# Expert weight ring deepened from four to eight slots, with gather and norm buffers re-placed and early loads reordered

A Trainium2 kernel in raw Bass, reviewed for correctness before it was run.

## The reference

~~~python
import jax
import jax.numpy as jnp
from jax import lax
import numpy as np
D_MODEL = 1024
BATCH = 1
SEQ = 1024
DEPTH = 1
DEC_BATCH = 1
DEC_SEQ = 64
PAST_LEN = 256
CHUNK = 64
HEAD_DIM = 64
N_FOX_HEADS = 8
N_SWA_HEADS = 8
N_SWA_KV = 2
SWA_GROUP = N_SWA_HEADS // N_SWA_KV
WINDOW = 128
WIN_CHUNKS = WINDOW // CHUNK
Q_BLOCK = 128
FOX_W = N_FOX_HEADS * HEAD_DIM
SWA_QW = N_SWA_HEADS * HEAD_DIM
SWA_KVW = N_SWA_KV * HEAD_DIM
MIX_W = FOX_W + SWA_QW
PROJ_W = 3 * FOX_W + N_FOX_HEADS + SWA_QW + 2 * SWA_KVW
N_GROUPS = 4
EXPERTS_PER_GROUP = 8
N_EXPERTS = N_GROUPS * EXPERTS_PER_GROUP
TOP_K = 2
D_EXPERT = 128
FORGET_BIAS = 4.0
EPS = 1e-6
SCALE = HEAD_DIM ** -0.5
F32 = jnp.float32
kernel_name = 'hybrid_fox_swa_hmoe_stream_step'
def rmsnorm(x, g):
    xf = x.astype(F32)
    y = xf * lax.rsqrt(jnp.mean(xf * xf, axis=-1, keepdims=True) + EPS)
    return y.astype(x.dtype) * g
def alibi_slopes(n):
    return jnp.asarray(2.0 ** (-8.0 * (np.arange(n, dtype=np.float32) + 1.0) / n), dtype=F32)
def project(x, g_norm, w_in, b_forget):
    b, s = x.shape[0], x.shape[1]
    h = rmsnorm(x, g_norm)
    p = jnp.einsum('bsd,dp->bsp', h, w_in)
    cuts = np.cumsum([FOX_W, FOX_W, FOX_W, N_FOX_HEADS, SWA_QW, SWA_KVW]).tolist()
    q_a, k_a, v_a, f_a, q_b, k_b, v_b = jnp.split(p, cuts, axis=-1)
    logf = jax.nn.log_sigmoid(f_a.astype(F32) + b_forget.astype(F32))
    return (q_a.reshape(b, s, N_FOX_HEADS, HEAD_DIM),
            k_a.reshape(b, s, N_FOX_HEADS, HEAD_DIM),
            v_a.reshape(b, s, N_FOX_HEADS, HEAD_DIM),
            logf,
            q_b.reshape(b, s, N_SWA_HEADS, HEAD_DIM),
            k_b.reshape(b, s, N_SWA_KV, HEAD_DIM),
            v_b.reshape(b, s, N_SWA_KV, HEAD_DIM))
def fox_prompt(q, k, v, logf):
    b, s, h, dh = q.shape
    nb = s // Q_BLOCK
    c_k = jnp.cumsum(logf, axis=1).transpose(0, 2, 1)
    qb = q.reshape(b, nb, Q_BLOCK, h, dh).transpose(1, 0, 2, 3, 4)
    cb = c_k.reshape(b, h, nb, Q_BLOCK).transpose(2, 0, 1, 3)
    kpos = jnp.arange(s)
    def block(args):
        qi, ci, i = args
        qpos = i * Q_BLOCK + jnp.arange(Q_BLOCK)
        sc = (jnp.einsum('bqhd,bkhd->bhqk', qi, k, preferred_element_type=F32) * SCALE
              + ci[..., None] - c_k[:, :, None, :])
        sc = jnp.where(kpos[None, :] <= qpos[:, None], sc, -jnp.inf)
        pr = jax.nn.softmax(sc, axis=-1)
        return jnp.einsum('bhqk,bkhd->bqhd', pr.astype(v.dtype), v)
    o = lax.map(block, (qb, cb, jnp.arange(nb)))
    return o.transpose(1, 0, 2, 3, 4).reshape(b, s, h, dh)
def fox_sample(q, k_new, v_new, logf_new, cache_k, cache_v, cache_logf):
    t = q.shape[1]
    p_len = cache_k.shape[1]
    k = jnp.concatenate([cache_k, k_new], axis=1)
    v = jnp.concatenate([cache_v, v_new], axis=1)
    c_k = jnp.cumsum(jnp.concatenate([cache_logf.astype(F32), logf_new], axis=1), axis=1).transpose(0, 2, 1)
    c_q = c_k[:, :, p_len:]
    sc = (jnp.einsum('bqhd,bkhd->bhqk', q, k, preferred_element_type=F32) * SCALE
          + c_q[..., None] - c_k[:, :, None, :])
    mask = jnp.arange(p_len + t)[None, :] <= (p_len + jnp.arange(t))[:, None]
    sc = jnp.where(mask, sc, -jnp.inf)
    pr = jax.nn.softmax(sc, axis=-1)
    return jnp.einsum('bhqk,bkhd->bqhd', pr.astype(v.dtype), v)
def sink_attention(q, k, v, bias, sinks):
    sc = jnp.einsum('...qhgd,...shd->...hgqs', q, k, preferred_element_type=F32) * SCALE + bias
    sink = sinks.astype(F32).reshape(N_SWA_KV, SWA_GROUP)[:, :, None]
    m = jnp.maximum(jnp.max(sc, axis=-1), sink)
    e = jnp.exp(sc - m[..., None])
    pr = e / (jnp.sum(e, axis=-1, keepdims=True) + jnp.exp(sink - m)[..., None])
    return jnp.einsum('...hgqs,...shd->...qhgd', pr.astype(v.dtype), v)
def swa_prompt(q, k, v, sinks):
    b, s = q.shape[0], q.shape[1]
    nc = s // CHUNK
    span = (WIN_CHUNKS + 1) * CHUNK
    qc = q.reshape(b, nc, CHUNK, N_SWA_KV, SWA_GROUP, HEAD_DIM)
    def windows(x):
        xc = x.reshape(b, nc, CHUNK, N_SWA_KV, HEAD_DIM)
        xp = jnp.pad(xc, ((0, 0), (WIN_CHUNKS, 0), (0, 0), (0, 0), (0, 0)))
        return jnp.concatenate([xp[:, j:j + nc] for j in range(WIN_CHUNKS + 1)], axis=2)
    kw, vw = windows(k), windows(v)
    qi = jnp.arange(CHUNK)
    kj = jnp.arange(span)
    dist = jnp.abs(qi[:, None] - (kj[None, :] - WIN_CHUNKS * CHUNK)).astype(F32)
    alibi = -alibi_slopes(N_SWA_HEADS).reshape(N_SWA_KV, SWA_GROUP, 1, 1) * dist
    valid = (jnp.arange(nc)[:, None] + kj[None, :] // CHUNK) >= WIN_CHUNKS
    bias = jnp.where(valid[:, None, None, None, :], alibi, -jnp.inf)
    o = sink_attention(qc, kw, vw, bias, sinks)
    return o.reshape(b, s, N_SWA_HEADS, HEAD_DIM)
def swa_sample(q, k_new, v_new, cache_k, cache_v, sinks):
    b, t = q.shape[0], q.shape[1]
    w = cache_k.shape[1]
    k = jnp.concatenate([cache_k, k_new], axis=1)
    v = jnp.concatenate([cache_v, v_new], axis=1)
    kpos = jnp.concatenate([jnp.arange(w) - w, jnp.arange(t)])
    dist = jnp.abs(jnp.arange(t)[:, None] - kpos[None, :]).astype(F32)
    bias = -alibi_slopes(N_SWA_HEADS).reshape(N_SWA_KV, SWA_GROUP, 1, 1) * dist
    o = sink_attention(q.reshape(b, t, N_SWA_KV, SWA_GROUP, HEAD_DIM), k, v, bias, sinks)
    return o.reshape(b, t, N_SWA_HEADS, HEAD_DIM)
def merge_heads(x, o_a, o_b, g_fox_out, g_swa_out, w_out):
    b, s = x.shape[0], x.shape[1]
    oa = rmsnorm(o_a.reshape(b, s, FOX_W), g_fox_out)
    ob = rmsnorm(o_b.reshape(b, s, SWA_QW), g_swa_out)
    return x + jnp.einsum('bsm,md->bsd', jnp.concatenate([oa, ob], axis=-1), w_out)
def hier_moe(h, w_rg, b_rg, w_re, b_re, w_gate, w_up, w_down):
    def per_row(hr):
        n = hr.shape[0]
        pg = jax.nn.softmax(jnp.einsum('sd,dg->sg', hr, w_rg, preferred_element_type=F32) + b_rg.astype(F32), axis=-1)
        g_idx = jnp.argmax(pg, axis=-1)
        p_grp = jnp.take_along_axis(pg, g_idx[:, None], axis=-1)
        le = (jnp.einsum('sd,de->se', hr, w_re, preferred_element_type=F32) + b_re.astype(F32)).reshape(n, N_GROUPS, EXPERTS_PER_GROUP)
        le = jnp.take_along_axis(le, g_idx[:, None, None], axis=1)[:, 0]
        w_top, i_top = lax.top_k(jax.nn.softmax(le, axis=-1), TOP_K)
        w_top = w_top / jnp.sum(w_top, axis=-1, keepdims=True) * p_grp
        e_idx = g_idx[:, None] * EXPERTS_PER_GROUP + i_top
        gate = jnp.sum(jax.nn.one_hot(e_idx, N_EXPERTS, dtype=F32) * w_top[..., None], axis=1)
        a = jnp.einsum('sd,edf->sef', hr, w_gate)
        u = jnp.einsum('sd,edf->sef', hr, w_up)
        hid = jax.nn.silu(a) * u * gate[..., None].astype(hr.dtype)
        return jnp.einsum('sef,efd->sd', hid, w_down)
    return lax.map(per_row, h)
def setup_inputs(seed: int = 0) -> dict:
    key = jax.random.key(seed)
    ks = jax.random.split(key, 24)
    nrm = jax.random.normal
    L = DEPTH
    return {
        'x_prompt': nrm(ks[0], (BATCH, SEQ, D_MODEL), F32),
        'x_sample': nrm(ks[1], (DEC_BATCH, DEC_SEQ, D_MODEL), F32),
        'cache_fox_k': nrm(ks[2], (L, DEC_BATCH, PAST_LEN, N_FOX_HEADS, HEAD_DIM), F32),
        'cache_fox_v': nrm(ks[3], (L, DEC_BATCH, PAST_LEN, N_FOX_HEADS, HEAD_DIM), F32),
        'cache_fox_logf': jax.nn.log_sigmoid(FORGET_BIAS + nrm(ks[4], (L, DEC_BATCH, PAST_LEN, N_FOX_HEADS), F32)),
        'cache_swa_k': nrm(ks[5], (L, DEC_BATCH, WINDOW, N_SWA_KV, HEAD_DIM), F32),
        'cache_swa_v': nrm(ks[6], (L, DEC_BATCH, WINDOW, N_SWA_KV, HEAD_DIM), F32),
        'g_mix_norm': 1.0 + 0.02 * nrm(ks[7], (L, D_MODEL), F32),
        'w_in': nrm(ks[8], (L, D_MODEL, PROJ_W), F32) * D_MODEL ** -0.5,
        'b_forget': FORGET_BIAS + 0.1 * nrm(ks[9], (L, N_FOX_HEADS), F32),
        'swa_sinks': 0.5 * nrm(ks[10], (L, N_SWA_HEADS), F32),
        'g_fox_out': 1.0 + 0.02 * nrm(ks[11], (L, FOX_W), F32),
        'g_swa_out': 1.0 + 0.02 * nrm(ks[12], (L, SWA_QW), F32),
        'w_out': nrm(ks[13], (L, MIX_W, D_MODEL), F32) * MIX_W ** -0.5,
        'g_ffn_norm': 1.0 + 0.02 * nrm(ks[14], (L, D_MODEL), F32),
        'w_router_group': nrm(ks[15], (L, D_MODEL, N_GROUPS), F32) * D_MODEL ** -0.5,
        'b_router_group': 0.01 * nrm(ks[16], (L, N_GROUPS), F32),
        'w_router_expert': nrm(ks[17], (L, D_MODEL, N_EXPERTS), F32) * D_MODEL ** -0.5,
        'b_router_expert': 0.01 * nrm(ks[18], (L, N_EXPERTS), F32),
        'w_gate': nrm(ks[19], (L, N_EXPERTS, D_MODEL, D_EXPERT), F32) * D_MODEL ** -0.5,
        'w_up': nrm(ks[20], (L, N_EXPERTS, D_MODEL, D_EXPERT), F32) * D_MODEL ** -0.5,
        'w_down': nrm(ks[21], (L, N_EXPERTS, D_EXPERT, D_MODEL), F32) * D_EXPERT ** -0.5,
        'g_final': 1.0 + 0.02 * nrm(ks[22], (D_MODEL,), F32),
    }
def reference(x_prompt, x_sample, cache_fox_k, cache_fox_v, cache_fox_logf, cache_swa_k, cache_swa_v,
              g_mix_norm, w_in, b_forget, swa_sinks, g_fox_out, g_swa_out, w_out, g_ffn_norm,
              w_router_group, b_router_group, w_router_expert, b_router_expert,
              w_gate, w_up, w_down, g_final):
    xp, xs = x_prompt, x_sample
    fk_p, fv_p, fl_p, sk_p, sv_p = [], [], [], [], []
    fk_s, fv_s, fl_s, sk_s, sv_s = [], [], [], [], []
    for l in range(DEPTH):
        moe_w = (w_router_group[l], b_router_group[l], w_router_expert[l], b_router_expert[l],
                 w_gate[l], w_up[l], w_down[l])
        q_a, k_a, v_a, lf, q_b, k_b, v_b = project(xp, g_mix_norm[l], w_in[l], b_forget[l])
        o_a = fox_prompt(q_a, k_a, v_a, lf)
        o_b = swa_prompt(q_b, k_b, v_b, swa_sinks[l])
        xp = merge_heads(xp, o_a, o_b, g_fox_out[l], g_swa_out[l], w_out[l])
        xp = xp + hier_moe(rmsnorm(xp, g_ffn_norm[l]), *moe_w)
        fk_p.append(k_a)
        fv_p.append(v_a)
        fl_p.append(lf)
        sk_p.append(k_b[:, -WINDOW:])
        sv_p.append(v_b[:, -WINDOW:])
        q_a, k_a, v_a, lf, q_b, k_b, v_b = project(xs, g_mix_norm[l], w_in[l], b_forget[l])
        o_a = fox_sample(q_a, k_a, v_a, lf, cache_fox_k[l], cache_fox_v[l], cache_fox_logf[l])
        o_b = swa_sample(q_b, k_b, v_b, cache_swa_k[l], cache_swa_v[l], swa_sinks[l])
        xs = merge_heads(xs, o_a, o_b, g_fox_out[l], g_swa_out[l], w_out[l])
        xs = xs + hier_moe(rmsnorm(xs, g_ffn_norm[l]), *moe_w)
        fk_s.append(k_a)
        fv_s.append(v_a)
        fl_s.append(lf)
        sk_s.append(k_b)
        sv_s.append(v_b)
    y_prompt = rmsnorm(xp, g_final)
    y_sample = rmsnorm(xs, g_final)
    fox_k_prompt = jnp.stack(fk_p, axis=0)
    fox_v_prompt = jnp.stack(fv_p, axis=0)
    fox_logf_prompt = jnp.stack(fl_p, axis=0)
    swa_k_prompt = jnp.stack(sk_p, axis=0)
    swa_v_prompt = jnp.stack(sv_p, axis=0)
    fox_k_sample = jnp.stack(fk_s, axis=0)
    fox_v_sample = jnp.stack(fv_s, axis=0)
    fox_logf_sample = jnp.stack(fl_s, axis=0)
    swa_k_sample = jnp.stack(sk_s, axis=0)
    swa_v_sample = jnp.stack(sv_s, axis=0)
    return (y_prompt, y_sample, fox_k_prompt, fox_v_prompt, fox_logf_prompt, swa_k_prompt, swa_v_prompt,
            fox_k_sample, fox_v_sample, fox_logf_sample, swa_k_sample, swa_v_sample)
_drawn_inputs = setup_inputs
def setup_inputs(seed=0):
    import zlib
    import numpy as np
    out = dict(_drawn_inputs(seed))
    spreads = {}
    factors = {'g_fox_out': 2.974,
     'b_router_group': 24.112,
     'b_router_expert': 5.239,
     'g_final': 7.943,
     'g_swa_out': 6.109,
     'g_ffn_norm': 4.204}
    for name, (base, spread) in spreads.items():
        noise = np.random.default_rng([zlib.crc32(name.encode()), seed]).standard_normal(out[name].shape)
        drawn = base * np.exp(spread * noise) if base else spread * noise
        out[name] = jnp.asarray(drawn.astype(out[name].dtype))
    for name, factor in factors.items():
        out[name] = (out[name] * factor).astype(out[name].dtype)
    return out
~~~

## The kernel before

This version passed the check below.

Parts that the change does not touch are left out, as marked.

~~~python
from contextlib import ExitStack
import concourse.bass as bass
import numpy as np
from concourse import mybir
F32 = mybir.dt.float32
F32R = mybir.dt.float32r
BF16 = mybir.dt.bfloat16
I32 = mybir.dt.int32
ALU = mybir.AluOpType
ACT = mybir.ActivationFunctionType
AX = mybir.AxisListType
P = 128
D = 1024
C = D // P
SEQ, DEC, PAST, WIN = 1024, 64, 256, 128
NP_T = SEQ // P
NT = NP_T + 1
SAMPLE = NP_T
NK = NT + PAST // P
DH = 64
NH = 8
QKV = 3 * NH * DH
SWA = NH * DH + 2 * 2 * DH
PROJ = QKV + NH + SWA
GRP, EPG = 4, 8
NE = GRP * EPG
FE = 128
NOVER = 2 * NT * P // P - 2
NTILES = NE + NOVER
TOK = NT * P
SCALE = DH ** -0.5
EPS = 1e-6
BIG = 1.0e30
SKIP = 1 << 20
WSLOT = 3 * D
NSLOT = 4
WG = 256
NG = (PROJ - NH) // WG
FOX_G = QKV // WG
def build(nc, t):
    ctx = ExitStack()
    with ctx:
        def sb(name, shape, dt=F32):
            return ctx.enter_context(nc.sbuf_tensor(name, shape, dt))
        def sem(name):
            return ctx.enter_context(nc.semaphore(name))
        ds = bass.ds
        def sb_at(name, shape):
            at_ = -(-nc.sbuf_base // 32) * 32
            return sb(name, shape), at_
        def rounded(name, base, first, *shape):
            n_ = int(np.prod(shape))
            r = nc.alloc_sbuf_tensor_at(name, [P, n_], F32R, offset=base + 4 * first)
            return r[:, :] if len(shape) == 1 else r[:, :].rearrange("p (a b) -> p a b", b=shape[1])
        def cut(region, at, *shape):
            n = int(np.prod(shape))
            ap = region[:, at:at + n]
            if len(shape) == 2:
                ap = ap.rearrange("p (a b) -> p a b", b=shape[1])
            return ap
        big, big_at = sb_at("big", [P, C * PROJ])
        xh = rounded("xh", big_at, 0, NT * C, P)
        xl = rounded("xl", big_at, NT * D, NT * C, P)
        wf_raw, wf_lo = cut(big, 2 * NT * D, C, NH), rounded("wf_lo", big_at, 2 * NT * D, C, NH)
        assert 2 * NT * D + C * NH <= C * PROJ
        o_all = big[:, 0:NT * D].rearrange("p (t n) -> p t n", t=NT)
        free0 = NT * D
        kT = [cut(big, free0 + u * NK * P, NK * P) for u in range(2)]
        qT = [cut(big, free0 + 2 * NK * P + u * NT * P, NT * P) for u in range(2)]
        at = free0 + 2 * NK * P + 2 * NT * P
        prob = [cut(big, at + u * SEQ, SEQ) for u in range(2)]
        probT = [cut(big, at + (2 + u) * SEQ, SEQ) for u in range(2)]
        skT = [cut(big, free0 + v * (NT + 1) * P, (NT + 1) * P) for v in range(2)]
        at = free0 + 2 * (NT + 1) * P
        sqT = [cut(big, at + u * NT * P, NT * P) for u in range(2)]
        at += 2 * NT * P
        sprob = [cut(big, at + u * 4 * P, 2, 2 * P) for u in range(2)]
        sprobT = [cut(big, at + (2 + u) * 4 * P, 4 * P) for u in range(2)]
        xr = [cut(big, free0 + u * D, D) for u in range(2)]
        on = [cut(big, free0 + (2 + u) * D, D) for u in range(2)]
        hh = [cut(big, free0 + (4 + u) * D, D) for u in range(2)]
        hhT = cut(big, free0 + 6 * D, C, P)
        at = free0
        rt = {}
        for name in ("lem", "eq", "oh1", "oh2", "run", "rank", "pos", "tmp", "q"):
            rt[name] = cut(big, at, NT, NE)
            at += NT * NE
        qi = cut(big, at, NT * NE).bitcast(I32)
        at += NT * NE
        for name in ("lg", "ohg", "eqg"):
            rt[name] = cut(big, at, NT, GRP)
            at += NT * GRP
        small = {}
        for name in ("m0", "m1", "m2", "i0", "i1", "i2", "den", "pg", "e21", "w1", "w2", "p1", "p2"):
            small[name] = cut(big, at, NT)
            at += NT
        nov = cut(big, at, 7, NE)
        at += 7 * NE
        ovi = cut(big, at, 2 * NE).bitcast(I32)
        at += 2 * NE
        ovc = cut(big, at, NOVER, NE)
        at += NOVER * NE
        ovf = cut(big, at, NOVER)
        at += NOVER
        ex = {}
        for name in ("e", "s", "r", "a", "hid", "hidT"):
            ex[name] = [cut(big, at + u * FE, FE) for u in range(2)]
            at += 2 * FE
        logit_t = cut(big, at, NT, GRP + NE)
        at += NT * (GRP + NE)
        maskb = cut(big, at, NT * NE // 2).bitcast(BF16)
        at += NT * NE // 2
        runb = cut(big, at, NT * NE // 2).bitcast(BF16)
        at += NT * NE // 2
        idx = cut(big, at, 8).bitcast(I32)
        at += 8
        ids = cut(big, at, 2 * NTILES).bitcast(I32)
        at += 2 * NTILES
        assert at <= C * PROJ - 2 * D
        fin = [cut(big, free0 + 7 * D + u * D, D) for u in range(2)]
        fox, fox_at = sb_at("fox", [P, NT * QKV + WSLOT])
        fox_t = fox[:, 0:NT * QKV].rearrange("p (t n) -> p t n", t=NT)
        w_out_h = rounded("w_out_h", fox_at, 0, C, D)
        swa = sb("swa", [P, NT * SWA])
        swa_t = swa[:, :].rearrange("p (t n) -> p t n", t=NT)
        w_out_at = NT * QKV + WSLOT - C * D
        w_out_raw = fox[:, w_out_at:w_out_at + C * D]
        w_out_l = rounded("w_out_l", fox_at, w_out_at, C, D)
        wslot = [cut(swa, 0, WSLOT), cut(swa, WSLOT, WSLOT), cut(fox, 0, WSLOT), cut(fox, WSLOT, WSLOT)]
        assert C * D <= w_out_at and 2 * WSLOT <= NT * SWA
        ya = [cut(fox, 2 * WSLOT + u * D, D) for u in range(4)]
        yb = [cut(fox, 2 * WSLOT + (4 + u) * D, D) for u in range(4)]
        work, work_at = sb_at("work", [P, 6 * D])
        x = [cut(work, u * D, D) for u in range(2)]
        xn = [cut(work, (2 + u) * D, D) for u in range(2)]
        wg_raw = [cut(work, 4 * D, C, WG), cut(work, 0, C, WG)]
        wg_lo = [rounded("wg_lo0", work_at, 4 * D, C, WG), rounded("wg_lo1", work_at, 0, C, WG)]
        wg_hi = [rounded("wg_hi0", fox_at, NT * QKV, C, WG), rounded("wg_hi1", work_at, 2 * D, C, WG)]
        wf_hi = rounded("wf_hi", fox_at, NT * QKV + C * WG, C, NH)
        at = 0
        ck = cut(work, at, 2, (NH + 1) * DH)
        at += 2 * (NH + 1) * DH
        cv = cut(work, at, 2, NH * DH)
        at += 2 * NH * DH
        kst = cut(work, at, NK, DH + 1)
        at += NK * (DH + 1)
        qst = cut(work, at, NT, DH + 1)
        at += NT * (DH + 1)
        skv = cut(work, at, 2 * 2 * DH)
        at += 2 * 2 * DH
        assert at <= 4 * D
        sqst = cut(work, at, NT, P)
        at += NT * P
        assert at <= 6 * D
        at = NT * QKV + C * (WG + NH)
        lz = cut(fox, at, 3 * NT * NH)
        at += 3 * NT * NH
        lsum = cut(fox, at, NK * NH)
        lsum_t = cut(fox, at, NK, NH)
        assert at + NK * NH <= NT * QKV + WSLOT
        hg = [cut(work, u * D, D) for u in range(2)] + [cut(big, C * PROJ - (2 - u) * D, D) for u in range(2)]
        hgT = [cut(work, (2 + u) * D, C, P) for u in range(2)]
        yo = [cut(work, (4 + u) * D, D) for u in range(2)]
        oTh = [rounded(f"oTh{u}", work_at, u * D, C, P) for u in range(2)]
        oTl = [rounded(f"oTl{u}", work_at, (2 + u) * D, C, P) for u in range(2)]
        cf = sb("cf", [P, 3 * P])
        ident, upto, ones = cf[:, 0:P], cf[:, P:2 * P], cf[:, 2 * P:3 * P]
        cb = sb("cb", [P, 4 * P + 2 * NH * P], BF16)
        identb, causal, before, onesb = (cb[:, n * P:(n + 1) * P] for n in range(4))
        alibi = cb[:, 4 * P:4 * P + 2 * NH * P]
        ci = sb("ci", [P, NT * 4], I32)
        cr = sb("cr", [P, NE + NT])
        g0 = sb("g0", [P, D])
        g1 = sb("g1", [P, D])
        bf = sb("bf", [P, NH])
        sink = sb("sink", [P, NH])
        nsink = sb("nsink", [P, NH])
        sraw = sb("sraw", [P, NH])
        br = sb("br", [P, GRP + NE])
        wr = sb("wr", [P, C * (GRP + NE)])
        wr_t = wr[:, :].rearrange("p (c e) -> p c e", c=C)
        lf = sb("lf", [P, NK * NH])
        lf_t = lf[:, :].rearrange("p (t h) -> p t h", t=NK)
        negc = sb("negc", [P, NK * (NH + 1)])
        negc_t = negc[:, :].rearrange("p (t h) -> p t h", t=NK)
        st = sb("st", [P, 16])
        eps = sb("eps", [P, 2])
        nm = sb("nm", [P, 16])
        rs = sb("rs", [P, 16])
        rc = sb("rc", [P, 8])
        wgt = sb("wgt", [P, 2 * NT])
        dest = sb("dest", [P, 2 * NT], I32)
        over = sb("over", [1, NOVER + 1], I32)
        ps = [ctx.enter_context(nc.psum_tensor(f"ps{b}", [P, 1024], F32)) for b in range(4)]
        bank = [ps[b // 2][:, 512 * (b % 2):512 * (b % 2) + 512] for b in range(8)]
        h_dram = nc.dram_tensor("h_rows", (TOK, D), F32, kind="Internal").ap()
        y_dram = nc.dram_tensor("y_rows", (2 * TOK, D), F32, kind="Internal").ap()
        id_dram = nc.dram_tensor("id_rows", (P * NTILES, 2), I32, kind="Internal").ap()
        names = """const_in gain_in small_in wf_in cache_in kv_out w_out_in g_late_in eps_set
            square_done rms_done rstd_done xn_done xT_done xh_done xl_done wg_hi_set wg_lo_set proj_done evac_v evac_s
            lf_v lf_s c_mm c_ready wo_hi_set wo_lo_set
            pad_set aug_set kv_staged st_T st_copied_s st_copied_v qk_done nmax_done exp_done pT_a pT_b cp_a cp_b pv_done o_done recip
            s_aug s_staged s_kT s_kcp s_qT_T s_qT_cp s_qk s_nm s_nmc s_exp s_sexp s_pT s_cpv s_cps s_pv s_rc s_od
            o_stat o_rms o_rstd on_done oT_done oTh_done oTl_done om_done x2_done h_stat h_rms h_rstd h_done h_out_a h_out_b hT_done hT_copied r_done
            r_step r_exp r_mask r_mm r_id id_init id_out id_in
            pool_went idx_set dst_set g_done gT_done gT_cs gT_cv gu_done e_done ev_step hid_done hidT_done hidT_cp dn_done y_cs y_cv hg_set
            v_idx v_g v_w v_gT v_gTc v_gu v_e v_s v_hid v_hT v_hTc v_dn v_y v_out experts_done
# ... lines 208 to 211 left out
        xr_in = [sem(f"xr_in{u}") for u in range(2)]
        w_in_slot = [sem(f"w_in_slot{k}") for k in range(NSLOT)]
        g_in = [sem(f"g_in{u}") for u in range(4)]
        y_out = [sem(f"y_out{u}") for u in range(2)]
# ... lines 216 to 227 left out
        EVAC_V, EVAC_S = 3 + (NG * NT + 1) // 2, 3 + NG * NT // 2
        STEPS = [(u, i) for u in range(2) for i in range(NT)]
        NS = len(STEPS)
        nblk = [i + 1 for i in range(NP_T)] + [1 + PAST // P]
        TWO = [i for i in range(NT) if nblk[i] > 4]
        SG = [("q", 0, 4), ("q", 4, 8), ("q", 8, 9), ("k", 0, 4), ("k", 4, 8), ("k", 8, 11)]
        SG_AT = {2: 0, 3: 1, 4: 2, 5: 3, 6: 4, 7: 5}
        SSG = [(0, 4), (4, 8), (8, 9)]
        SSG_AT = {2: 0, 4: 1, 6: 2}
        WO_AT = (4, 8, 12, 16)
# ... lines 238 to 243 left out
        def _(sp):
            sp.dma_start(x[0], x_rows[0:P, :]).then_inc(x_in[0], 16)
            sp.dma_start(g0[:, :], row(t["g_mix_norm"].rearrange("l d -> (l d)"), D)).then_inc(s["gain_in"], 16)
            sp.dma_start(cf[:, :], t["const_f"]).then_inc(s["const_in"], 16)
            sp.dma_start(wg_raw[0], wg_cols(0)).then_inc(wg_in[0], 16)
            sp.dma_start(wf_raw, w_in_dram[:, :, QKV:QKV + NH]).then_inc(s["wf_in"], 16)
            sp.dma_start(x[1], x_rows[P:2 * P, :]).then_inc(x_in[1], 16)
            small_loads = [
# ... lines 252 to 281 left out
            sp.wait_ge(s["evac_s"], EVAC_S)
            sp.dma_start(g0[:, :], row(t["g_ffn_norm"].rearrange("l d -> (l d)"), D)).then_inc(s["g_late_in"], 16)
            for n, name in ((1, "fox_k"), (2, "fox_v")):
                cols = slice(n * 512, (n + 1) * 512)
# ... lines 286 to 303 left out
            sp.dma_start(w_out_raw.rearrange("p (c n) -> p c n", c=C), t["w_out"].rearrange("l (c p) n -> p (l c) n", p=P)).then_inc(s["w_out_in"], 16)
            def expert(k, gate, up, down):
                sp.dma_start(wslot[k][:, 0:D].rearrange("p (c f) -> p c f", c=C), gate).then_inc(w_in_slot[k], 16)
                sp.dma_start(wslot[k][:, D:2 * D].rearrange("p (c f) -> p c f", c=C), up).then_inc(w_in_slot[k], 16)
                sp.dma_start(wslot[k][:, 2 * D:3 * D], down).then_inc(w_in_slot[k], 16)
            wg = t["w_gate"].rearrange("l e (p c) f -> (l e) p c f", c=C)
            wu = t["w_up"].rearrange("l e (p c) f -> (l e) p c f", c=C)
            wd = t["w_down"].rearrange("l e f d -> (l e) f d")
            sp.wait_ge(s["s_pv"], 2 * NS)
            for k in (0, 1):
                expert(k, wg[k], wu[k], wd[k])
            def load_xr(i, u, rows):
                src = x_rows[ds(i * P, P), :] if rows == P else xs_rows
                sp.dma_start(xr[u][0:rows, :], src).then_inc(xr_in[u], 16)
            for u in range(2):
                load_xr(u, u, P)
            def send_h(i, u):
                sp.wait_ge(s["h_done"], i + 1)
                sp.dma_start(h_dram[ds(i * P, P), :], hh[u]).then_inc(s["h_out_b" if u else "h_out_a"], 16)
            with sp.Fori(0, NP_T // 2 - 1) as j:
                for u in range(2):
                    sp.wait_ge(s["x2_done"], (j * 2 + (u + 1)) * 2)
                    load_xr(j * 2 + (u + 2), u, P)
                    send_h(j * 2 + u, u)
            sp.wait_ge(s["x2_done"], (NT - 2) * 2)
            load_xr(NT - 1, 0, DEC)
            for i in range(NT - 3, NT):
                send_h(i, i % 2)
            sp.wait_ge(s["on_done"], 2 * NT)
            sp.dma_start(g1[:, :], row(t["g_final"], D)).then_inc(s["g_late_in"], 16)
            sp.wait_ge(s["om_done"], NT)
            for k in (2, 3):
                expert(k, wg[k], wu[k], wd[k])
            sp.wait_ge(s["r_id"], 1)
            sp.dma_start(id_dram.rearrange("(p t) w -> p (t w)", p=P), ids[:, :]).then_inc(s["id_init"], 16)
            sp.wait_ge(s["id_out"], 16 * 2 * NT)
            sp.dma_start(ids[:, :], id_dram.rearrange("(p t) w -> p (t w)", p=P)).then_inc(s["id_in"], 16)
            with sp.Fori(1, NE // NSLOT) as j:
                for k in range(NSLOT):
                    sp.wait_ge(s["dn_done"], j * NSLOT + (k + 1 - NSLOT))
                    e = j * NSLOT + k
                    expert(k, wg[ds(e, 1)].rearrange("e p c f -> p (e c) f"), wu[ds(e, 1)].rearrange("e p c f -> p (e c) f"),
                           wd[ds(e, 1)].rearrange("e f d -> (e f) d"))
            sp.wait_ge(s["dn_done"], NE)
            sp.wait_ge(s["id_in"], 16)
            n_over = sp.value_load(over[0:1, 0:1], min_val=0, max_val=NOVER)
            with sp.If(n_over > 0):
                with sp.Fori(0, NOVER) as k:
                    with sp.If(k < n_over):
                        e = sp.value_load(over[0:1, ds(k + 1, 1)], min_val=0, max_val=NE - 1)
                        sp.wait_ge(s["v_dn"], k + 1)
                        for n, w in ((0, wg), (1, wu)):
                            sp.dma_start(wslot[0][:, n * D:(n + 1) * D].rearrange("p (c f) -> p c f", c=C),
                                         w[ds(e, 1)].rearrange("e p c f -> p (e c) f")).then_inc(s["v_w"], 16)
                        sp.dma_start(wslot[0][:, 2 * D:3 * D], wd[ds(e, 1)].rearrange("e f d -> (e f) d")).then_inc(s["v_w"], 16)
            sp.wait_ge(s["experts_done"], 1)
            def load_y(i, u, rows):
                sp.dma_start(ya[u][0:rows, :], y_dram[ds(i * P, rows), :]).then_inc(y_in[u], 16)
                sp.dma_start(yb[u][0:rows, :], y_dram[ds(i * P + TOK, rows), :]).then_inc(y_in[u], 16)
            def store(i, u):
                sp.wait_ge(s["f_fin"], i + 1)
                sp.dma_start(t["y_prompt"].rearrange("a s d -> (a s) d")[ds(i * P, P), :], fin[u]).then_inc(s["f_out_b" if u else "f_out_a"], 16)
            for i in range(4):
                load_y(i, i, P)
            for i in range(NT):
                if i + 4 < NT:
                    sp.wait_ge(s["f_acc"], i * 2 + 2)
# ... lines 371 to 376 left out
            sp.wait_ge(s["f_out_b"], 16 * 4)
        @block.gpsimd
        def _(pool):
            pool.wait_ge(s["proj_done"], NT * (NG - 1))
            pool.wait_ge(s["cache_in"], 64)
            pool.memset(qst[:, :, DH:DH + 1], 1.0 / SCALE).then_inc(s["pad_set"], 1)
            pool.memset(ck[:, :, NH * DH:], 0.0).then_inc(s["pad_set"], 1)
            pool.wait_ge(s["pad_set"], 2)
            def stage(h, done, first=False):
                if not first:
                    pool.wait_ge(s["st_T"], done)
                pool.tensor_copy(qst[:, :, 0:DH], fox_t[:, :, ds(h * DH, DH)])
                pool.tensor_copy(kst[:, 0:NT, 0:DH], fox_t[:, :, ds(h * DH + NH * DH, DH)])
                pool.tensor_copy(kst[:, NT:NK, 0:DH], ck[:, :, ds(h * DH, DH)])
                if first:
                    pool.wait_ge(s["c_ready"], 1)
                pool.tensor_copy(kst[:, :, DH:DH + 1], negc_t[:, :, ds(h, 1)]).then_inc(s["kv_staged"], 1)
            stage(0, 0, True)
            with pool.Fori(0, NH) as h:
                stage(h + 1, h * 6 + 6)
            def s_stage(g, done, first=False):
                if not first:
                    pool.wait_ge(s["s_qT_T"], done)
                pool.tensor_copy(sqst[:, :, 0:DH], swa_t[:, :, ds(g * DH, DH)])
                pool.tensor_copy(sqst[:, :, DH:P], swa_t[:, :, ds(g * DH + 4 * DH, DH)]).then_inc(s["s_staged"], 1)
            pool.wait_ge(s["evac_v"], EVAC_V)
            pool.wait_ge(s["evac_s"], EVAC_S)
            s_stage(0, 0, True)
            with pool.Fori(0, 4) as g:
                s_stage(g + 1, g * 3 + 3)
            pool.wait_ge(s["om_done"], NT)
            for k in range(4):
                pool.memset(hg[k], 0.0).then_inc(s["hg_set"], 1)
            pool.wait_ge(s["r_mm"], 2)
            pool.memset(ids[:, :], SKIP).then_inc(s["r_id"], 1)
            pool.wait_ge(s["id_init"], 16)
            pool.wait_ge(s["r_mask"], 2)
            for i in range(NT):
                for c in range(2):
                    n = 2 * i + c
                    pool.indirect_dma_start(
                        out=id_dram, out_offset=bass.IndirectOffsetOnAxis(ap=dest[:, n:n + 1], axis=0),
                        in_=ci[:, 2 * n:2 * n + 2], in_offset=None,
                        bounds_check=P * NTILES - 1, oob_is_err=False).then_inc(s["id_out"], 16)
            pool.wait_ge(s["hg_set"], 4)
            pool.wait_ge(s["id_in"], 16)
            for i in range(2):
                pool.wait_ge(s["h_out_a"], 16 * 5)
                pool.wait_ge(s["h_out_b"], 16 * 4)
            def gather(tt, k):
                pool.tensor_copy(idx[:, k:k + 1], ids[:, ds(tt * 2, 1)]).then_inc(s["idx_set"], 1)
                pool.wait_ge(s["idx_set"], tt + 1)
                pool.sem_inc(s["pool_went"], 1)
                pool.indirect_dma_start(
                    out=hg[k], out_offset=None, in_=h_dram,
                    in_offset=bass.IndirectOffsetOnAxis(ap=idx[:, k:k + 1], axis=0),
                    bounds_check=TOK - 1, oob_is_err=False).then_inc(g_in[k], 16)
            def scatter(tt, k):
                u = k % 2
                if not (isinstance(tt, int) and tt < 2):
                    pool.wait_ge(y_out[u], (tt - u) * 8)
                pool.tensor_copy(idx[:, 4 + u:5 + u], ids[:, ds(tt * 2 + 1, 1)]).then_inc(s["dst_set"], 1)
                pool.wait_ge(s["dst_set"], tt + 1)
                pool.wait_ge(s["y_cs"], tt + 1)
                pool.wait_ge(s["y_cv"], tt + 1)
# ... lines 442 to 465 left out
            with pool.If(n_over > 0):
                with pool.Fori(0, NOVER) as k:
                    with pool.If(k < n_over):
# ... lines 469 to 471 left out
                        pool.indirect_dma_start(
                            out=hg[0], out_offset=None, in_=h_dram,
                            in_offset=bass.IndirectOffsetOnAxis(ap=idx[:, 0:1], axis=0),
                            bounds_check=TOK - 1, oob_is_err=False).then_inc(s["v_g"], 16)
# ... lines 476 to 484 left out
        def _(act):
# ... lines 486 to 611 left out
            with act.Fori(0, 2) as it:
                sexp(it, 0)
                for k in range(NS):
# ... lines 615 to 620 left out
                    if k in WO_AT:
                        act.wait_ge(s["w_out_in"], 16)
                        c = it * (C // 2) + WO_AT.index(k)
                        act.activation(w_out_h[:, ds(c, 1), :].rearrange("p a n -> p (a n)"), fox[:, ds(c * D + w_out_at, D)],
                                       ACT.Copy).then_inc(s["wo_hi_set"], 1)
            act.wait_ge(s["s_od"], 2 * NS + 1)
            def norm_o(i, u):
                if not (isinstance(i, int) and i < 2):
                    act.wait_ge(s["oT_done"], i * 2 - 2)
                for v in range(2):
                    act.activation(on[u][:, 512 * v:512 * v + 512], o_all[:, ds(i, 1), 512 * v:512 * v + 512].rearrange("p a n -> p (a n)"),
                                   ACT.Square, accum_out=st[:, 2 * u + v:2 * u + v + 1]).then_inc(s["o_stat"], 1)
                act.wait_ge(s["o_stat"], i * 2 + 2)
# ... lines 634 to 640 left out
            def norm_h(i, u):
                act.wait_ge(s["x2_done"], i * 2 + 2)
                if not (isinstance(i, int) and i < 2):
                    act.wait_ge(s["hT_done"], i * 2 - 2)
                    act.wait_ge(s["h_out_b" if u else "h_out_a"], (i - u) * 8)
                act.activation(hh[u], o_all[:, ds(i, 1), :].rearrange("p a n -> p (a n)"), ACT.Square,
                               accum_out=st[:, 12:13]).then_inc(s["h_stat"], 1)
                act.wait_ge(s["h_stat"], i + 1)
                act.activation(st[:, 13:14], st[:, 12:13], ACT.Sqrt, bias=eps[:, 0:1], scale=1.0 / D).then_inc(s["h_rms"], 1)
            def copy_hT(i):
                if not (isinstance(i, int) and i < 1):
                    act.wait_ge(s["r_done"], i)
                for b in range(2):
                    act.wait_ge(s["hT_done"], i * 2 + (b + 1))
# ... lines 655 to 691 left out
            def copy_y(tt, u):
# ... lines 693 to 695 left out
                act.activation(yo[u][:, 0:512], bank[4], ACT.Copy).then_inc(s["y_cs"], 1)
            def estep(tt, u, last=2):
                if last >= 1:
                    gate_exp(tt + 1, 1 - u)
                copy_hid(tt, u)
                if last >= 2:
                    copy_gT(tt + 2, u)
                copy_y(tt, u)
            copy_gT(0, 0)
            copy_gT(1, 1)
            gate_exp(0, 0)
            estep(0, 0)
            estep(1, 1)
            with act.Fori(1, NE // 2 - 1) as j:
                for u in range(2):
                    estep(j * 2 + u, u)
            estep(NE - 2, 0, 1)
            estep(NE - 1, 1, 0)
            n_over = act.value_load(over[0:1, 0:1], min_val=0, max_val=NOVER)
            with act.If(n_over > 0):
# ... lines 716 to 741 left out
        def _(dve):
# ... lines 743 to 748 left out
            def scale_x(i, u):
                dve.wait_ge(s["rms_done"], i + 1)
                dve.reciprocal(st[:, 4 + u:5 + u], st[:, 2 + u:3 + u]).then_inc(s["rstd_done"], 1)
                dve.wait_ge(s["rstd_done"], i + 1)
                dve.scalar_tensor_tensor(out=xn[u], in0=x[u], scalar=st[:, 4 + u:5 + u], in1=g0[:, :],
                                         op0=ALU.mult, op1=ALU.mult).then_inc(s["xn_done"], 1)
            def low_x(i):
# ... lines 756 to 910 left out
            with dve.Fori(0, 2) as it:
                smax(it, 0)
                smax(it, 1)
                for k in range(NS):
# ... lines 915 to 919 left out
                    if k in WO_AT:
                        c = it * (C // 2) + WO_AT.index(k)
                        dve.wait_ge(s["wo_hi_set"], c + 1)
                        dve.tensor_tensor(w_out_l[:, ds(c, 1), :].rearrange("p a n -> p (a n)"), fox[:, ds(c * D + w_out_at, D)],
                                          w_out_h[:, ds(c, 1), :].rearrange("p a n -> p (a n)").bitcast(F32),
                                          ALU.subtract).then_inc(s["wo_lo_set"], 1)
                snorm(it, NS - 1)
            dve.wait_ge(s["s_od"], 2 * NS + 1)
            def scale_o(i, u):
# ... lines 929 to 931 left out
                for v in range(2):
                    cols = slice(512 * v, 512 * v + 512)
                    dve.scalar_tensor_tensor(out=on[u][:, cols], in0=o_all[:, ds(i, 1), cols].rearrange("p a n -> p (a n)"),
                                             scalar=st[:, 8 + 2 * u + v:9 + 2 * u + v], in1=g1[:, cols],
                                             op0=ALU.mult, op1=ALU.mult).then_inc(s["on_done"], 1)
# ... lines 937 to 944 left out
            def scale_h(i, u):
                dve.wait_ge(s["h_rms"], i + 1)
                dve.reciprocal(st[:, 14:15], st[:, 13:14]).then_inc(s["h_rstd"], 1)
                dve.wait_ge(s["h_rstd"], i + 1)
                dve.scalar_tensor_tensor(out=hh[u], in0=o_all[:, ds(i, 1), :].rearrange("p a n -> p (a n)"),
                                         scalar=st[:, 14:15], in1=g0[:, :], op0=ALU.mult, op1=ALU.mult).then_inc(s["h_done"], 1)
            def low_o(i, u):
                if not (isinstance(i, int) and i < 2):
# ... lines 953 to 971 left out
            def link(ins):
                cnt[0] += 1
                ins.then_inc(s["r_step"], 1)
                dve.wait_ge(s["r_step"], cnt[0])
            dve.wait_ge(s["r_done"], NT)
            dve.wait_ge(s["h_out_a"], 16 * 5)
            dve.wait_ge(s["h_out_b"], 16 * 4)
# ... lines 979 to 1015 left out
            link(dve.tensor_tensor(wgt[:, NT:2 * NT], wgt[:, 0:NT], small["e21"], ALU.mult))
            dve.wait_ge(s["r_mm"], 2)
            link(dve.tensor_copy(rt["rank"].rearrange("p t e -> p (t e)"), bank[0][:, 0:NT * NE]))
            cntp = bank[1][:, 0:NE]
# ... lines 1020 to 1078 left out
            gate(0, 0)
            def estep(tt, u, last=2):
                if last >= 2:
                    copy_gT(tt + 2, u)
                if last >= 1:
                    gate(tt + 1, 1 - u)
                copy_y(tt, u)
            estep(0, 0)
            estep(1, 1)
            with dve.Fori(1, NE // 2 - 1) as j:
                for u in range(2):
                    estep(j * 2 + u, u)
            estep(NE - 2, 0, 1)
            estep(NE - 1, 1, 0)
            n_over = dve.value_load(over[0:1, 0:1], min_val=0, max_val=NOVER)
            with dve.If(n_over > 0):
# ... lines 1095 to 1130 left out
        def _(pe):
# ... lines 1132 to 1351 left out
            def transpose_o(i, u):
# ... lines 1353 to 1357 left out
                for c in range(C):
                    mm = pe.transpose(bank[c // 4][:, (c % 4) * P:(c % 4) * P + P], on[u][:, c * P:(c + 1) * P], ident)
                    if c % 4 == 3:
                        mm.then_inc(s["oT_done"], 1)
            def out_proj(i, u, between=None):
# ... lines 1363 to 1370 left out
                mm.then_inc(s["om_done"], 1)
            def transpose_h(i, u, last):
                pe.wait_ge(s["h_done"], i + 1)
                pe.wait_ge(s["oTl_done"], last * 2 + 2)
                if not (isinstance(i, int) and i < 1):
                    pe.wait_ge(s["hT_copied"], i * 2)
                src = hh[u].rearrange("p (k c) -> p c k", c=C)
                for c in range(C):
                    mm = pe.transpose(bank[c // 4][:, (c % 4) * P:(c % 4) * P + P], src[:, c, :], ident)
                    if c % 4 == 3:
                        mm.then_inc(s["hT_done"], 1)
            def router(i):
                pe.wait_ge(s["hT_copied"], i * 2 + 2)
                for c in range(C):
                    mm = pe.matmul(bank[6][:, ds(i * (GRP + NE), GRP + NE)], hhT[:, c, :], wr_t[:, c, :],
                                   start=(c == 0), stop=(c == C - 1))
                mm.then_inc(s["r_done"], 1)
            def ostep(i, u, more=True):
                if not (isinstance(i, int) and i == NT - 1):
# ... lines 1390 to 1409 left out
            pe.matmul(bank[0][:, 0:NT * NE], before, maskb[:, :], start=True, stop=False)
            pe.matmul(bank[0][:, 0:NT * NE], onesb, runb[:, :], start=False, stop=True).then_inc(s["r_mm"], 1)
            pe.matmul(bank[1][:, 0:NE], onesb, runb[:, (NT - 1) * NE:NT * NE], start=True, stop=False)
            pe.matmul(bank[1][:, 0:NE], onesb, maskb[:, (NT - 1) * NE:NT * NE], start=False, stop=True).then_inc(s["r_mm"], 1)
            def transpose_g(u, sig):
                src = hg[u].rearrange("p (k c) -> p c k", c=C)
                for c in range(C):
                    mm = pe.transpose(bank[c // 4][:, (c % 4) * P:(c % 4) * P + P], src[:, c, :], ident)
# ... lines 1418 to 1424 left out
                mm.then_inc(sig, 1)
            def down(u, w, sig):
                for n in range(2):
                    mm = pe.matmul(bank[4 + n], ex["hidT"][u], w[:, 2 * D + 512 * n:2 * D + 512 * n + 512], start=True, stop=True)
                mm.then_inc(sig, 1)
            def tg(tt, j, k):
                pe.wait_ge(g_in[k], j * 16 + 16)
                if not (isinstance(tt, int) and tt < 1):
                    pe.wait_ge(s["gT_cs"], tt)
                    pe.wait_ge(s["gT_cv"], tt)
                transpose_g(k, s["gT_done"])
            def gu(tt, j, k):
                u = k % 2
                pe.wait_ge(w_in_slot[k], j * 48 + 48)
                pe.wait_ge(s["gT_cs"], tt + 1)
                pe.wait_ge(s["gT_cv"], tt + 1)
                if not (isinstance(tt, int) and tt < 2):
                    pe.wait_ge(s["hid_done"], tt - 1)
                gate_up(u, wslot[k], s["gu_done"])
            def hd(tt, k):
                u = k % 2
                pe.wait_ge(s["hid_done"], tt + 1)
                if not (isinstance(tt, int) and tt < 1):
                    pe.wait_ge(s["hidT_cp"], tt)
                pe.transpose(bank[6][:, 0:P], ex["hid"][u], ident).then_inc(s["hidT_done"], 1)
            def dn(tt, k):
                pe.wait_ge(s["hidT_cp"], tt + 1)
                if not (isinstance(tt, int) and tt < 1):
                    pe.wait_ge(s["y_cs"], tt)
                    pe.wait_ge(s["y_cv"], tt)
                down(k % 2, wslot[k], s["dn_done"])
            def estep(tt, j4, k, last=2):
                if last >= 1:
                    gu(tt + 1, j4 + (k + 1) // NSLOT, (k + 1) % NSLOT)
                hd(tt, k)
                if last >= 2:
                    tg(tt + 2, j4 + (k + 2) // 4, (k + 2) % 4)
                dn(tt, k)
            pe.wait_ge(s["r_mask"], 3)
            tg(0, 0, 0)
            tg(1, 0, 1)
            gu(0, 0, 0)
            for tt in range(4):
                estep(tt, 0, tt)
            with pe.Fori(1, NE // NSLOT - 1) as j:
                for k in range(NSLOT):
                    estep(j * NSLOT + k, j, k)
            for tt in range(NE - NSLOT, NE):
                estep(tt, tt // NSLOT, tt % NSLOT, min(2, NE - 1 - tt))
            pe.sem_inc(s["v_dn"], 1)
            n_over = pe.value_load(over[0:1, 0:1], min_val=0, max_val=NOVER)
            with pe.If(n_over > 0):
                with pe.Fori(0, NOVER) as k:
                    with pe.If(k < n_over):
                        pe.wait_ge(s["v_g"], k * 16 + 16)
                        transpose_g(0, s["v_gT"])
                        pe.wait_ge(s["v_gTc"], k * 2 + 2)
                        pe.wait_ge(s["v_w"], k * 48 + 48)
                        gate_up(0, wslot[0], s["v_gu"])
                        pe.wait_ge(s["v_hid"], k + 1)
                        pe.transpose(bank[6][:, 0:P], ex["hid"][0], ident).then_inc(s["v_hT"], 1)
                        pe.wait_ge(s["v_hTc"], k + 1)
                        down(0, wslot[0], s["v_dn"])
            pe.wait_ge(s["experts_done"], 1)
_INS = ['x_prompt', 'x_sample', 'cache_fox_k', 'cache_fox_v', 'cache_fox_logf', 'cache_swa_k', 'cache_swa_v',
        'g_mix_norm', 'w_in', 'b_forget', 'swa_sinks', 'g_fox_out', 'g_swa_out', 'w_out', 'g_ffn_norm',
        'w_router_group', 'b_router_group', 'w_router_expert', 'b_router_expert', 'w_gate', 'w_up', 'w_down', 'g_final']
_OUTS = [('y_prompt', (1, SEQ, D)), ('y_sample', (1, DEC, D)),
         ('fox_k_prompt', (1, 1, SEQ, NH, DH)), ('fox_v_prompt', (1, 1, SEQ, NH, DH)), ('fox_logf_prompt', (1, 1, SEQ, NH)),
         ('swa_k_prompt', (1, 1, WIN, 2, DH)), ('swa_v_prompt', (1, 1, WIN, 2, DH)),
         ('fox_k_sample', (1, 1, DEC, NH, DH)), ('fox_v_sample', (1, 1, DEC, NH, DH)), ('fox_logf_sample', (1, 1, DEC, NH)),
         ('swa_k_sample', (1, 1, DEC, 2, DH)), ('swa_v_sample', (1, 1, DEC, 2, DH))]
def constants():
    r = np.arange(P)
# ... lines 1499 to 1514 left out
def kernel(**inputs):
# ... lines 1516 to 1519 left out
    for name, a in [(n, inputs[n]) for n in _INS] + list(constants().items()):
        a = np.ascontiguousarray(a)
        arrays[f"in_{name}"] = a
        t[name] = nc.dram_tensor(f"in_{name}", a.shape, mybir.dt.from_np(a.dtype), kind="ExternalInput").ap()
    for name, shape in _OUTS:
        t[name] = nc.dram_tensor(f"out_{name}", shape, F32, kind="ExternalOutput").ap()
# ... lines 1526 to 1529 left out
~~~

## The change

The change keeps eight experts' weights in flight instead of four, so that the weight stream starts earlier and runs further ahead of the TensorE expert loop. The new slots go into the part of `fox` freed after the output projection and the tail of `big`. The gather tiles `hg[2]` and `hg[3]` move to the end of `fox` and to `g0`. `on` and `hh` swap places, so the id table can be cleared and three more slots loaded once the router matmuls finish.

~~~diff
--- before.py
+++ after.py
@@ -32,9 +32,9 @@
 EPS = 1e-6
 BIG = 1.0e30
 SKIP = 1 << 20
 WSLOT = 3 * D
-NSLOT = 4
+NSLOT = 8
 WG = 256
 NG = (PROJ - NH) // WG
 FOX_G = QKV // WG
 def build(nc, t):
@@ -76,10 +76,10 @@
         at += 2 * NT * P
         sprob = [cut(big, at + u * 4 * P, 2, 2 * P) for u in range(2)]
         sprobT = [cut(big, at + (2 + u) * 4 * P, 4 * P) for u in range(2)]
         xr = [cut(big, free0 + u * D, D) for u in range(2)]
-        on = [cut(big, free0 + (2 + u) * D, D) for u in range(2)]
-        hh = [cut(big, free0 + (4 + u) * D, D) for u in range(2)]
+        on = [cut(big, free0 + (4 + u) * D, D) for u in range(2)]
+        hh = [cut(big, free0 + (2 + u) * D, D) for u in range(2)]
         hhT = cut(big, free0 + 6 * D, C, P)
         at = free0
         rt = {}
         for name in ("lem", "eq", "oh1", "oh2", "run", "rank", "pos", "tmp", "q"):
@@ -115,9 +115,9 @@
         idx = cut(big, at, 8).bitcast(I32)
         at += 8
         ids = cut(big, at, 2 * NTILES).bitcast(I32)
         at += 2 * NTILES
-        assert at <= C * PROJ - 2 * D
+        assert at <= C * PROJ - WSLOT
         fin = [cut(big, free0 + 7 * D + u * D, D) for u in range(2)]
         fox, fox_at = sb_at("fox", [P, NT * QKV + WSLOT])
         fox_t = fox[:, 0:NT * QKV].rearrange("p (t n) -> p t n", t=NT)
         w_out_h = rounded("w_out_h", fox_at, 0, C, D)
@@ -125,10 +125,11 @@
         swa_t = swa[:, :].rearrange("p (t n) -> p t n", t=NT)
         w_out_at = NT * QKV + WSLOT - C * D
         w_out_raw = fox[:, w_out_at:w_out_at + C * D]
         w_out_l = rounded("w_out_l", fox_at, w_out_at, C, D)
-        wslot = [cut(swa, 0, WSLOT), cut(swa, WSLOT, WSLOT), cut(fox, 0, WSLOT), cut(fox, WSLOT, WSLOT)]
-        assert C * D <= w_out_at and 2 * WSLOT <= NT * SWA
+        wslot = ([cut(swa, k * WSLOT, WSLOT) for k in range(2)] + [cut(fox, k * WSLOT, WSLOT) for k in range(5)]
+                 + [cut(big, C * PROJ - WSLOT, WSLOT)])
+        assert C * D <= w_out_at and 2 * WSLOT <= NT * SWA and 5 * WSLOT + D <= NT * QKV + WSLOT
         ya = [cut(fox, 2 * WSLOT + u * D, D) for u in range(4)]
         yb = [cut(fox, 2 * WSLOT + (4 + u) * D, D) for u in range(4)]
         work, work_at = sb_at("work", [P, 6 * D])
         x = [cut(work, u * D, D) for u in range(2)]
@@ -157,9 +158,8 @@
         at += 3 * NT * NH
         lsum = cut(fox, at, NK * NH)
         lsum_t = cut(fox, at, NK, NH)
         assert at + NK * NH <= NT * QKV + WSLOT
-        hg = [cut(work, u * D, D) for u in range(2)] + [cut(big, C * PROJ - (2 - u) * D, D) for u in range(2)]
         hgT = [cut(work, (2 + u) * D, C, P) for u in range(2)]
         yo = [cut(work, (4 + u) * D, D) for u in range(2)]
         oTh = [rounded(f"oTh{u}", work_at, u * D, C, P) for u in range(2)]
         oTl = [rounded(f"oTl{u}", work_at, (2 + u) * D, C, P) for u in range(2)]
@@ -170,8 +170,9 @@
         alibi = cb[:, 4 * P:4 * P + 2 * NH * P]
         ci = sb("ci", [P, NT * 4], I32)
         cr = sb("cr", [P, NE + NT])
         g0 = sb("g0", [P, D])
+        hg = [cut(work, 0, D), cut(work, D, D), cut(fox, 5 * WSLOT, D), g0[:, :]]
         g1 = sb("g1", [P, D])
         bf = sb("bf", [P, NH])
         sink = sb("sink", [P, NH])
         nsink = sb("nsink", [P, NH])
@@ -331,12 +332,14 @@
                 send_h(i, i % 2)
             sp.wait_ge(s["on_done"], 2 * NT)
             sp.dma_start(g1[:, :], row(t["g_final"], D)).then_inc(s["g_late_in"], 16)
             sp.wait_ge(s["om_done"], NT)
-            for k in (2, 3):
+            for k in (2, 3, 4):
                 expert(k, wg[k], wu[k], wd[k])
             sp.wait_ge(s["r_id"], 1)
             sp.dma_start(id_dram.rearrange("(p t) w -> p (t w)", p=P), ids[:, :]).then_inc(s["id_init"], 16)
+            for k in (5, 6, 7):
+                expert(k, wg[k], wu[k], wd[k])
             sp.wait_ge(s["id_out"], 16 * 2 * NT)
             sp.dma_start(ids[:, :], id_dram.rearrange("(p t) w -> p (t w)", p=P)).then_inc(s["id_in"], 16)
             with sp.Fori(1, NE // NSLOT) as j:
                 for k in range(NSLOT):
@@ -404,11 +407,12 @@
             s_stage(0, 0, True)
             with pool.Fori(0, 4) as g:
                 s_stage(g + 1, g * 3 + 3)
             pool.wait_ge(s["om_done"], NT)
+            pool.wait_ge(s["h_done"], NT)
             for k in range(4):
                 pool.memset(hg[k], 0.0).then_inc(s["hg_set"], 1)
-            pool.wait_ge(s["r_mm"], 2)
+            pool.wait_ge(s["r_done"], NT)
             pool.memset(ids[:, :], SKIP).then_inc(s["r_id"], 1)
             pool.wait_ge(s["id_init"], 16)
             pool.wait_ge(s["r_mask"], 2)
             for i in range(NT):
@@ -1452,20 +1456,20 @@
                 if not (isinstance(tt, int) and tt < 1):
                     pe.wait_ge(s["y_cs"], tt)
                     pe.wait_ge(s["y_cv"], tt)
                 down(k % 2, wslot[k], s["dn_done"])
-            def estep(tt, j4, k, last=2):
+            def estep(tt, j, k, last=2):
                 if last >= 1:
-                    gu(tt + 1, j4 + (k + 1) // NSLOT, (k + 1) % NSLOT)
+                    gu(tt + 1, j + (k + 1) // NSLOT, (k + 1) % NSLOT)
                 hd(tt, k)
                 if last >= 2:
-                    tg(tt + 2, j4 + (k + 2) // 4, (k + 2) % 4)
+                    tg(tt + 2, j * 2 + (k + 2) // 4, (k + 2) % 4)
                 dn(tt, k)
             pe.wait_ge(s["r_mask"], 3)
             tg(0, 0, 0)
             tg(1, 0, 1)
             gu(0, 0, 0)
-            for tt in range(4):
+            for tt in range(NSLOT):
                 estep(tt, 0, tt)
             with pe.Fori(1, NE // NSLOT - 1) as j:
                 for k in range(NSLOT):
                     estep(j * NSLOT + k, j, k)
~~~

## The check

The check is the build for the chip, then a run in the instruction-level simulator with its race detector on. The run must end, and the outputs must be finite and agree with the reference within bounds. The ways it can end:

A. it passes
B. a data race: two accesses to the same memory (SBUF, PSUM or DRAM) that nothing orders, a PSUM bank conflict among them
C. a semaphore race: a wait that different increments can meet, or an increment or clear that is not ordered with a wait and can change what the wait sees
D. deadlock or hang: instructions wait on each other for ever, whether the build finds the cycle, the simulator stops, or the run times out
E. NaN or inf turns up in an output or on the way
F. wrong values: finite, but they differ from the reference by more than the check allows
G. a read of memory that was never written or still holds another tile's data, or an access out of bounds
H. the build refuses the kernel: no space, an operand or instruction that the hardware rules do not allow, or a check of the builder such as low-precision accumulation
I. the chip stops the program with an error

## The review, before the run

**Layout.**
- `C * PROJ` is 18496. The router and expert scratch starts at 9216 and ends, with `ids`, at 15389. The new limit `C * PROJ - WSLOT` is 15424, so the assert holds by 35 words.
- `wslot[7]` is `big[15424:18496]`.
- `wslot[2..6]` are `fox[0:15360]`, and `hg[2]` is `fox[15360:16384]`. `fox` has 16896 columns, so they are adjacent and disjoint.
- `xr`, `hh`, `on` and `hhT` now sit at 9216, 11264, 13312 and 15360, and are disjoint.

**`ids` cleared earlier.** `ids` is 15293..15389. It overlaps `on[1]` (14336..15360) and the head of `hhT`.
- Pool waits `om_done` NT, so the transposes that read `on` are done. It then waits `r_done` NT, so all reads of `hhT` are done.
- Dropping `r_mm` would have been unsafe with the old placement, because `hh[1]` lay there and its store could still be reading. After the swap `hh` is 11264..13312 and does not meet `ids`.
- The later `r_mask` wait still guards `dest`.

**Router scratch over `hh`.** `q`, `lg`, `small`, `nov` and others now lie over `hh`. DVE waits for `h_out_a` 80 and `h_out_b` 64 before the router chain. ScalarE's share depends on values from that chain. `ex` touches the last words of `hh[1]`, but its first write follows gathers that Pool issues after both `h_out` waits.

**`wslot[7]`.** It overlaps `hhT` and later `fin`. SP loads it after `r_id`, which follows `r_done` NT. `fin` is written after the `ya`/`yb` loads, which SP issues after `dn_done` NE.

**`wslot[4..6]`.**
- They lie over `w_out_h`/`w_out_l`; SP's `om_done` NT wait covers both.
- Columns 8192..8704 belong to neither weight half. They last held keys of token tile 5, read by Pool's staging and by the key store. Pool's SWA staging follows the first, and SP's output-projection wait follows that. The hidden key-store wait must already protect the `w_out` load over neighbouring keys.
- `ya`/`yb` (6144..14336) now reuse these slots, but only after `dn_done` NE.

**`hg[2]`, `hg[3]`.** `hg[2]` lies over `w_out_l`, covered by `om_done`. `hg[3]` is `g0`, last read by `scale_h`, whose final operation raises `h_done` once per tile. The added wait for NT = 9 is therefore exact. `g_final` goes to `g1`, not `g0`.

**Ring counts.**
- SP preloads slots 0..7, then runs `Fori(1, 4)`. For expert e = 8j + k it waits `dn_done >= 8j + k - 7`, which is e - 8 finished.
- Each trip adds 48 to `w_in_slot[k]`, and PE waits `j * 48 + 48`.
- PE covers tt 0..7, then j = 1, 2 (8..23), then 24..31.
- At tt = 7, `gu(8, 1, 0)` waits 96 on slot 0 and `tg(9, 2, 1)` waits 48 on `g_in[1]`. Tile 9 is the third use of gather slot 1, so this is right.
- In general (tt + 2) // 4 equals `j * 2 + (k + 2) // 4`. Parity `k % 2` still equals tt % 2.

**Deadlock.** `h_done` and `r_done` depend on nothing Pool does later. SP's `r_id` wait needs only those, and loads 5..7 precede the `id_out` wait without feeding it. No cycle appears.

**Semaphores.** Four more `w_in_slot` semaphores stay well below 256, the count on the core, of which some are reserved. The new Pool waits use counters raised by one engine in order.

**Overflow path and numerics.** The overflow path still uses `wslot[0]` and `hg[0]` after `dn_done` NE. No arithmetic changes, and all four gather tiles are still zeroed before use.

**Least trusted.** Pool's main gather/scatter loop is not shown. It must use a literal 4 for gather slots rather than `NSLOT`. The visible `range(4)` for `g_in`, `hg` and `hg_set` and PE's literal `% 4` suggest it does. Second is SP's loop body, which doubles to 24 DMAs at runtime addresses, a small risk at build.

Chances: A 86%, B 4%, C 1%, D 3%, E 0.5%, F 2%, G 1%, H 2%, I 0.5%.

Forecast: A

## The result

The version passed the check.

## An earlier try

An earlier version of this change failed with a data race:

~~~text
RaceCondition: Single-core race (core 0)
WRITE(big) without proper synchronization with prior op READ(big) that updates h_out_b to 64, but this WRITE only waited on h_out_b >= 48. The prior op is SDMA packets on HWDGE queue of SP (qSPDynamicHW) engines 0,1,2,3,4,5,6,7,8,9,10,11,12,13,14,15 (#71 on engine 0).
Prior Instruction I-217 :  SP DMACopy wait:S[h_done]>=8 out=[dt.float32@h_rows_set+917504:[[1024, 128], [1, 1024]]] in=[dt.float32@big_set+14336:[[18496, 128], [1, 1024]]] queue=qSPDynamicHW mode=Copy oob_is_err=True cce_op=AluOpType.bypass single_packet=False ant_dge_precooked=True  update:S[h_out_b]+=16
Current Instruction I-526 :  PL Memset wait:S[r_done]>=9 out=[dt.int32@big_set+15293:[[18496, 128], [1, 96]]] mode=Const constant=1048576  update:S[r_id]++1
~~~

From that version to this one:

~~~diff
--- before.py
+++ after.py
@@ -71,20 +71,20 @@
         prob = [cut(big, at + u * SEQ, SEQ) for u in range(2)]
         probT = [cut(big, at + (2 + u) * SEQ, SEQ) for u in range(2)]
         skT = [cut(big, free0 + v * (NT + 1) * P, (NT + 1) * P) for v in range(2)]
         at = free0 + 2 * (NT + 1) * P
         sqT = [cut(big, at + u * NT * P, NT * P) for u in range(2)]
         at += 2 * NT * P
         sprob = [cut(big, at + u * 4 * P, 2, 2 * P) for u in range(2)]
         sprobT = [cut(big, at + (2 + u) * 4 * P, 4 * P) for u in range(2)]
         xr = [cut(big, free0 + u * D, D) for u in range(2)]
-        on = [cut(big, free0 + (2 + u) * D, D) for u in range(2)]
-        hh = [cut(big, free0 + (4 + u) * D, D) for u in range(2)]
+        on = [cut(big, free0 + (4 + u) * D, D) for u in range(2)]
+        hh = [cut(big, free0 + (2 + u) * D, D) for u in range(2)]
         hhT = cut(big, free0 + 6 * D, C, P)
         at = free0
         rt = {}
         for name in ("lem", "eq", "oh1", "oh2", "run", "rank", "pos", "tmp", "q"):
             rt[name] = cut(big, at, NT, NE)
             at += NT * NE
         qi = cut(big, at, NT * NE).bitcast(I32)
         at += NT * NE
         for name in ("lg", "ohg", "eqg"):
~~~

## Which parts matter

Each of these was run through the same check:

- the change without its part at lines 36 to 36 (from `NSLOT = 4`) of the kernel before: was refused by the build ("IndexError: list index out of range /   line 1530, in kernel: build(nc, t) /   line 244, in build: @block.sync")
- the change without its part at lines 80 to 119 (from `on = [cut(big, free0 + (2 + u) * D, D) for u in range(2)]`) of the kernel before: failed with a data race ("RaceCondition: Single-core race (core 0) / WRITE(big) without proper synchronization with prior op READ(big) that updates h_out_b to 64, but this WRITE only waited on h_out_b >= 48. The prior op is SDMA packets on HWDGE queue of SP (qSPDynamicHW) engines 0,1,2,3,4,5,6,7,8,9,10,11,12,13,14,15 (#71 on engine 0). / Prior Instruction I-217 :  SP DMACopy wait:S[h_done]>=8 out=[dt.float32@h_rows_set+917504:[[1024, 128], [1, 1024]]] in=[dt.float32@big_set+14336:[[18496, 128], [1, 1024]]] queue=qSPDynamicHW mode=Copy oob_is_err=True cce_op=AluOpType.bypass singl")
- the change without its part at lines 339 to 410 (from `sp.wait_ge(s["id_out"], 16 * 2 * NT)`) of the kernel before: failed with a data race ("RaceCondition: Single-core race (core 0) / WRITE(g0) without proper synchronization with prior op READ(g0) which is DVE instruction #757, but this WRITE is only synchronized with DVE instructions through #753. / Prior Instruction I-3539 : DVE TensorScalarPtr wait:S[h_rstd]>=8 out=[dt.float32@big_set+12288:[[18496, 128], [1, 1024]]] in=[dt.float32@big_set+7168:[[18496, 128], [1, 1024]], dt.float32@st_set+14:[[16, 128], [1, 1]], dt.float32@g0_set:[[1024, 128], [1, 1024]]] op0=AluOpType.mult reverse0=False op1=AluOpType.mult reverse1=False apply_transpose=F")

## Why

Four places carried the risk. The runs bear directly on the first two.

**The id table and the `hh` store.** Pool now clears `ids` after `pool.wait_ge(s["r_done"], NT)` instead of after `r_mm`. `ids` is `big[15293:15389]`.

With the old placement `hh[1]` was `big[14336:15360]`, so 67 words were shared. The last odd store, `send_h(7, 1)`, reads `hh[1]` and takes `h_out_b` to 64. Nothing before `r_done` waits for that value. The strongest wait on that path is in `norm_h` for tile 7, `(i - u) * 8` = 48. The tool reports the same number: "this WRITE only waited on h_out_b >= 48".

The old `r_mm` wait had covered this. Those matmuls come from DVE's router chain, which starts after `dve.wait_ge(s["h_out_b"], 16 * 4)`.

The swap makes `hh` `big[11264:13312]`, which does not meet `ids`. What `ids` now overlaps is `on[1]` and the first 29 columns of `hhT`. Both are read by TensorE, and those reads are closed by `om_done` NT and `r_done` NT. The earlier try failed on exactly this race. So did the run without the part at lines 80 to 119.

**The gather tile in `g0`.** `hg[3]` is now `g0`, which `scale_h` reads as the FFN gain. `pool.wait_ge(s["h_done"], NT)` stands before the memsets, and `scale_h` raises `h_done` once on its last operation, so 9 means all nine tiles have been read.

Without the part at lines 339 to 410 the check reported an unordered `WRITE(g0)`. The reader was the DVE instruction with `h_rstd>=8`, input `big+7168` and output `big+12288`: `scale_h` for tile 7. `om_done` NT alone is therefore not enough. That part also holds the `r_done` swap and the loads of slots 5 to 7, and the printed text stops before the writing instruction. The run does not isolate one line, but the named tensor points to the `h_done` wait.

**Counts in the deeper ring.**
- SP preloads slots 0 to 7, and `Fori(1, 4)` loads the other 24 experts.
- Expert e = 8j + k waits `dn_done >= 8j + k - 7`, so the slot's previous expert has finished.
- TensorE runs tiles 0 to 7, then 8 to 23, then 24 to 31, with `j * 48 + 48` on each slot's semaphore.
- Gathers still use four tiles, so the weight trip j and the gather trip differ. Tile 10, prefetched at tt = 8, is the third use of `hg[2]` and needs 48 on `g_in[2]`. `j * 2 + (k + 2) // 4` gives 2, hence 48. The old formula with this j would give 32 and let the transpose run before the third gather landed (not run).

**Slots in reused memory.**
- `wslot[4]` to `wslot[6]` and `hg[2]` lie over the output weights, apart from `fox` columns 8192 to 8704 in `wslot[4]`, and follow `om_done` NT.
- `wslot[7]` starts at 15424, 35 words after `ids` ends. SP loads it after `r_id`, hence after the last read of `hhT`.
- `ya`, `yb` and `fin` come after `dn_done` NE.

With `NSLOT = 4` kept, the build stops with "list index out of range". This fits `w_in_slot` having four entries while `expert(4, ...)` is called.

The slot layout, the SP load of slot 4 and the TensorE index change were not left out singly (not run). Pool's main gather loop is not printed; only the pass speaks for it. Whether the deeper ring saves time is not shown.

## On a chip

The pass does not show that eight slots make the expert loop faster on a chip; no timing is shown. The Trainium skill's "DMA: Bandwidth & Descriptors" says that DMAs share the same 16 engines and that only the full semaphore count means the data has landed. The visible ring waits ask for the full 48 per slot, which rests on the code, but no chip run is shown.

## The review in hindsight

The forecast was right. The deciding step was "Dropping `r_mm` would have been unsafe with the old placement, because `hh[1]` lay there and its store could still be reading". It was followed by the new range of `hh`, which "does not meet `ids`". That is the race of the earlier try and of the run without the placement part, found by computing the column ranges.

The second deciding step was `hg[3]` as `g0`: "The added wait for NT = 9 is therefore exact." The `WRITE(g0)` report in the run without the Pool part fits it.

The gather count was also worked with a real tile, `tg(9, 2, 1)` waiting for 48. That tile has j = 0, where the old formula gives the same count, so it is the review's general identity, `j * 2 + (k + 2) // 4` for (tt + 2) // 4, that checks the split between eight weight slots and four gather tiles.

One claim was weaker than its wording. "Four more `w_in_slot` semaphores stay well below 256" was stated without a count, and part of the semaphore list is left out above. It did not affect the forecast.

## What to carry to other kernels

When a wait is replaced by an earlier one, list everything the old wait implied, including DMA stores that had to drain first, and compute whether the newly early write overlaps any memory they read or write. Here 67 shared words were enough for a race, and swapping `hh` with `on` removed it. When a constant tile is reused as scratch, check that a wait covers the completion of every reader's last read; `om_done`, which Pool already waited for, did not cover it.
